# A change to a kernel

A Trainium2 kernel in raw Bass. Each change is traced through the code before it is run; then its result is given, and at the end why.

## The inputs

From the reference program:

~~~python
D_MODEL = 1024
BATCH = 1
SEQ = 256
DEPTH = 1
DEC_BATCH = 8
DEC_SEQ = 16
PAST_LEN = 128
CHUNK = 64
D_MIX = D_MODEL
D_RET = D_MIX // 2
D_CONV = D_MIX - D_RET
N_RET_HEADS = 4
HEAD_DIM = D_RET // N_RET_HEADS
CONV_W = 3
N_EXPERTS = 32
TOP_K = 4
D_FF = D_MODEL
SWIGLU_LIMIT = 7.0
SWIGLU_ALPHA = 1.702
ROPE_BASE = 10000.0
LN_EPS = 1e-5
GN_EPS = 1e-5
MOE_BLOCK = 128
DEEPNORM_ALPHA = (2.0 * DEPTH) ** 0.25
DEEPNORM_BETA = (8.0 * DEPTH) ** -0.25
D_IN_PROJ = 4 * D_RET + 3 * D_CONV
kernel_name = "hybrid_retention_shortconv_moe_step"
_drawn_inputs = setup_inputs
def setup_inputs(seed: int = 0) -> dict:
    key = jax.random.key(seed)
    ks = jax.random.split(key, 24)
    f32 = jnp.float32
    nrm = lambda k, shape, scale: jax.random.normal(k, shape, f32) * scale
    return {
        "x_prompt": nrm(ks[0], (BATCH, SEQ, D_MODEL), 1.0),
        "x_sample": nrm(ks[1], (DEC_BATCH, DEC_SEQ, D_MODEL), 1.0),
        "state_retention": nrm(ks[2], (DEPTH, DEC_BATCH, N_RET_HEADS, HEAD_DIM, HEAD_DIM), 0.3),
        "state_conv": nrm(ks[3], (DEPTH, DEC_BATCH, CONV_W - 1, D_CONV), 1.0),
        "w_in": nrm(ks[4], (DEPTH, D_MODEL, D_IN_PROJ), D_MODEL ** -0.5),
        "beta_ret": 1.0 + nrm(ks[5], (DEPTH, D_RET), 0.02),
        "beta_conv": 1.0 + nrm(ks[6], (DEPTH, D_CONV), 0.02),
        "conv_w": nrm(ks[7], (DEPTH, CONV_W, D_CONV), CONV_W ** -0.5),
        "conv_b": nrm(ks[8], (DEPTH, D_CONV), 0.02),
        "w_out": nrm(ks[9], (DEPTH, D_MIX, D_MODEL), D_MIX ** -0.5 * DEEPNORM_BETA),
        "ln1_g": 1.0 + nrm(ks[10], (DEPTH, D_MODEL), 0.02),
        "ln1_b": nrm(ks[11], (DEPTH, D_MODEL), 0.02),
        "w_router": nrm(ks[12], (DEPTH, D_MODEL, N_EXPERTS), D_MODEL ** -0.5),
        "b_router": nrm(ks[13], (DEPTH, N_EXPERTS), 0.01),
        "w_gu": nrm(ks[14], (DEPTH, N_EXPERTS, D_MODEL, 2 * D_FF), D_MODEL ** -0.5),
        "b_gu": nrm(ks[15], (DEPTH, N_EXPERTS, 2 * D_FF), 0.01),
        "w_down": nrm(ks[16], (DEPTH, N_EXPERTS, D_FF, D_MODEL), D_FF ** -0.5 * DEEPNORM_BETA),
        "b_down": nrm(ks[17], (DEPTH, N_EXPERTS, D_MODEL), 0.01),
        "ln2_g": 1.0 + nrm(ks[18], (DEPTH, D_MODEL), 0.02),
        "ln2_b": nrm(ks[19], (DEPTH, D_MODEL), 0.02),
    }
def setup_inputs(seed=0):
    import zlib
    import numpy as np
    out = dict(_drawn_inputs(seed))
    spreads = {}
    factors = {'beta_ret': 4.618,
     'beta_conv': 3.648,
     'conv_b': 3.727,
     'b_router': 3.477,
     'b_gu': 8.0,
     'b_down': 8.0,
     'ln2_g': 2.895,
     'ln2_b': 2.841}
    for name, (base, spread) in spreads.items():
        noise = np.random.default_rng([zlib.crc32(name.encode()), seed]).standard_normal(out[name].shape)
        drawn = base * np.exp(spread * noise) if base else spread * noise
        out[name] = __import__('jax').numpy.asarray(drawn.astype(out[name].dtype))
    for name, factor in factors.items():
        out[name] = (out[name] * factor).astype(out[name].dtype)
    return out
~~~

## The kernel

This version passes the check below. Parts that the changes do not touch are left out, as marked.

~~~python
import math
from contextlib import ExitStack
import numpy as np
import concourse.bass as bass
from concourse import mybir
F32 = mybir.dt.float32
BF16 = mybir.dt.bfloat16
F32R = mybir.dt.float32r
I32 = mybir.dt.int32
U32 = mybir.dt.uint32
ALU = mybir.AluOpType
ACT = mybir.ActivationFunctionType
# ... lines 13 to 15 left out
SEQ, STREAMS, STEP = 256, 8, 16
PAST = 128
T = SEQ + STREAMS * STEP
NT = T // 128
PT = SEQ // 128
DR = 512
H, HD = 4, 128
# ... lines 23 to 40 left out
IN_COLS = [0, DR, 2 * DR, 3 * DR, 4 * DR + DC, 4 * DR + 2 * DC, 4 * DR]
IN_PIECES = 2 * len(IN_COLS)
PARTS = 2
OUT_PIECES = 4
MIX_PIECES = IN_PIECES + OUT_PIECES
GU_PIECES, DN_PIECES = 8, 4
PAIR_PIECES = 2 * (GU_PIECES + DN_PIECES)
SIDE = tuple(range(WIDE, WIDE + 4))
FIRST_FILLS = PAIR_PIECES - len(SIDE)
OLD_ROOMS = WIDE - RING + 1
CW = SEQ + 2 + STREAMS * (STEP + 2)
ZW = CW - 2
C_ID, C_IOTA, C_TRI, C_BM, C_TRIR, C_EC, C_SEL, C_OV, C_THR, C_HALF = np.cumsum(
    [0, 128, 1 + SLOTS, 128, 8, 96, 1, 32, OV, MORE]).tolist()
C_W = C_HALF + OV // 4
M_COS, M_SIN, M_QD, M_KD = np.cumsum([0, NT * 64, NT * 64, H * STEP]).tolist()
M_W = M_KD + NT * H
def constants():
    c = np.zeros((128, C_W), np.float32)
    p = np.arange(128)
# ... lines 61 to 67 stand in the diff
    c[:, C_OV:C_OV + OV] = np.arange(OV)
    c[:, C_THR:C_THR + MORE] = SLOTS * np.arange(1, MORE + 1)
    c[:, C_HALF:] = 4 * np.arange(OV // 4)
    gamma = 1.0 - 2.0 ** (-5.0 - np.arange(H))
    lg = np.log(gamma)
    m = np.zeros((128, M_W), np.float32)
    pos = np.stack([p, 128 + p, PAST + p % STEP], 1).astype(np.float32)
    inv = (np.float32(10000.0) ** (-np.arange(0, HD, 2, dtype=np.float32) / np.float32(HD))).astype(np.float32)
    ang = (pos[:, :, None] * inv).astype(np.float32)
    m[:, M_COS:M_SIN] = np.cos(ang).reshape(128, -1)
    m[:, M_SIN:M_QD] = np.sin(ang).reshape(128, -1)
    m[:, M_QD:M_KD] = np.exp(lg[:, None] * (np.arange(STEP) + 1.0)).reshape(1, -1)
    scale = HD ** -0.5
    left = np.stack([255 - p, 127 - p, STEP - 1 - p % STEP], 1)
    m[:, M_KD:] = (np.exp(lg * left[:, :, None]) * scale).reshape(128, -1)
    d = np.zeros((128, H, 4, 128))
    diff = p[None, :] - p[:, None]
    same = (p[None, :] // STEP) == (p[:, None] // STEP)
    for h in range(H):
        near = np.where(diff >= 0, np.exp(lg[h] * np.maximum(diff, 0)), 0.0)
# ... lines 88 to 91 left out
    return c, m, (d * scale).reshape(128, H * 512).astype(np.float32), np.exp(lg * STEP)
def build(nc, x_tok, x_t, s_ret, conv_in, w_in, w_out, chan, beta_ret, ln1, ln2, w_router, b_router,
          w_gu, b_gu, w_down, b_down, consts, mconsts, dmask, y_out, retp_out, rets_out, conv_out):
    carry = constants()[3]
    es = ExitStack()
    with es:
        def sb(name, shape, dt=F32, ctx=es):
            return ctx.enter_context(nc.sbuf_tensor(name, shape, dt))
        def sem(name):
            return es.enter_context(nc.semaphore(name))
        with ExitStack() as early:
            w_parts = sb("w_parts", [128, PARTS, 2, PW // 2], F32R, early)
        ring = sb("ring", [128, RING, PW])
        with ExitStack() as early:
            x_lo = sb("x_lo", [128, KC, T], F32R, early)
        xy = sb("xy", [128, NT, D])
        hid = sb("hid", [128, NT, D])
        lnp = sb("lnp", [128, 2, D])
        cst = sb("cst", [128, C_W])
        biasp = sb("biasp", [3 * E, 3 * D], BF16)
        sel_all = sb("sel_all", [3 * E, NB])
        rank_all = sb("rank_all", [128, NT, NB])
        gate_all = sb("gate_all", [128, NT, NB])
        etab = sb("etab", [1, OV], I32)
        ntab = sb("ntab", [1, 2], I32)
        stat = sb("stat", [128, NT, 2, 6])
        mv = sb("mv", [128, NT, 2])
        veps = sb("veps", [128, NT])
        rstd = sb("rstd", [128, NT])
        shift = sb("shift", [128, NT])
        minus_half = sb("minus_half", [128, 16])
        ident = cst[:, C_ID:C_ID + 128]
        bank = [es.enter_context(nc.psum_tensor(f"bank{i}", [128, 512], F32)) for i in range(8)]
        mix = ExitStack()
        with ExitStack() as early:
            x_hi = sb("x_hi", [128, KC, T], F32R, early)
        xt = sb("xt", [128, KC, T], ctx=mix)
        qkt = sb("qkt", [128, 2 * H, T], ctx=mix)
        qo = sb("qo", [128, NT, DR], ctx=mix)
        gg = sb("gg", [128, NT, DR], ctx=mix)
        vv = sb("vv", [128, NT, DR], ctx=mix)
        zu = sb("zu", [128, CT * (ZW + CW)], ctx=mix)
        st0 = sb("st0", [128, H, STREAMS * HD], ctx=mix)
        kk = sb("kk", [128, NT, DR], ctx=mix)
        tmp = sb("tmp", [128, 2, DR], ctx=mix)
        mcst = sb("mcst", [128, M_W], ctx=mix)
        z = zu[:, 0:CT * ZW].rearrange("p (c n) -> p c n", c=CT)
        u = zu[:, CT * ZW:].rearrange("p (c n) -> p c n", c=CT)
        bias32 = zu[0:3 * E, 0:3 * D]
        chn = sb("chn", [128, CT, 5], ctx=mix)
        btr = sb("btr", [128, H], ctx=mix)
        cin = sb("cin", [128, CT, STREAMS, 2], ctx=mix)
        ust = sb("ust", [128, CT, 2 + 2 * STREAMS], ctx=mix)
        gst = sb("gst", [128, NT, H, 6], ctx=mix)
        gmv = sb("gmv", [128, NT, H, 2], ctx=mix)
        gve = sb("gve", [128, NT, H], ctx=mix)
# ... lines 148 to 154 left out
        room = vv[:, :, :].rearrange("p a b -> p (a b)")
        cut = [0]
        def carve(words):
            cut[0] += words
            assert cut[0] <= NT * DR
# ... lines 160 to 170 left out
        qmask = hflat[:, H * 512:H * 512 + 1024]
        dm = lnp[:, :, :].rearrange("p a b -> p (a b)")
        qT, kT = qkt[:, 0:H, :], qkt[:, H:2 * H, :]
# ... lines 174 to 185 left out
        with ExitStack() as gap:
            over_q = sb("over_q", [128, PW], ctx=gap)
            sb("kept_free", [128, (KC + 2 * H) * T + 2 * NT * DR - (4 * D + 3 * T + SLOTS + 3 * 512) - PW], ctx=gap)
            sb("kept_router", [128, NT * DR], ctx=gap)
# ... lines 190 to 209 left out
        qm_ready, qm_used = sem("qm_ready"), sem("qm_used")
# ... lines 211 to 213 left out
        vm_ready, sts_mm, sts_out = sem("vm_ready"), sem("sts_mm"), sem("sts_out")
# ... lines 215 to 257 left out
        block = es.enter_context(nc.Block())
        @block.sync
        def _(sp):
# ... lines 261 to 277 left out
            def expert_piece(j, ea, eb, dst):
                if j < 2 * GU_PIECES:
                    e, k = (ea, eb)[j // GU_PIECES], (j % GU_PIECES) * 128
                    return sp.dma_start(dst.unsqueeze(1), w_gu[bass.ds(e, 1), k:k + 128, :]
# ... lines 282 to 335 left out
            for t in (1, 0, 2):
                for n in range(2):
# ... lines 338 to 341 left out
                    o = slice(n * 512, (n + 1) * 512)
# ... lines 343 to 346 left out
        def _(pe):
# ... lines 348 to 376 left out
            def tok_proj(group, banks):
                proj(group, NT, tok_mm, lambda t, x, w: (bank[banks[t]][:, :], x[:, t * 128:(t + 1) * 128], w))
# ... lines 379 to 401 left out
            for n, (src, b) in enumerate(((qo, 0), (qo, 1), (qo, 2), (kk, 7), (kk, 6), (kk, 0))):
# ... lines 403 to 407 left out
                mm.then_inc(qk_t, 1)
            def banks_after_g(c):
                if c < NT:
                    pe.wait_ge(g_out, c + 1)
                else:
                    pe.wait_ge(qk_t_out, 5)
            chan_proj(4, banks_after_g)
            pe.wait_ge(qk_t_out, 6)
            for h, b in enumerate((0, 1, 2, 7)):
                pe.matmul(bank[b][:, 0:256], kT[:, h, 0:128], qT[:, h, 0:256], start=True, stop=True)
                pe.matmul(bank[b][:, 256:384], kT[:, h, 128:256], qT[:, h, 128:256], start=True, stop=True)
                pe.matmul(bank[b][:, 384:512], kT[:, h, 256:384], qT[:, h, 256:384], start=True, stop=True)\
                    .then_inc(score_mm, 1)
            pe.wait_ge(c_out, CT)
            chan_proj(5)
            pe.wait_ge(score_out, H)
            pe.wait_ge(st_in, 16 * H)
            for h in range(H):
                o = slice(h * 128, (h + 1) * 128)
                s = scores[:, h, :]
# ... lines 428 to 438 stand in the diff
                o = slice(h * 128, (h + 1) * 128)
                pe.matmul(bank[7][:, o], kk[:, 0, o], vv[:, 0, o], start=True, stop=False)
                mm = pe.matmul(bank[7][:, o], kk[:, 1, o], vv[:, 1, o], start=False, stop=True)
            mm.then_inc(stp_mm, 1)
            pe.wait_ge(u_out, CT)
            chan_proj(6)
            pe.wait_ge(o_ready_m, NT)
            pe.wait_ge(stp_out, 1)
            for h, b in enumerate((0, 1, 2, 7)):
                for t in range(NT):
# ... lines 449 to 462 stand in the diff
            tr_banks = (0, 1)
            def wout(t, n, between={}):
                for c in range(KC):
                    if (t, n) == (0, 0) and c < H:
                        pe.wait_ge(o_t_out, c + 1)
                    if (t, n, c) == (0, 0, H):
                        pe.wait_ge(conv_ready, CT)
                    if c in between:
                        between[c]()
                    w = room(mixer_room(IN_PIECES + c // 2)).rearrange("p (k n) -> p k n", n=D)
                    mm = pe.matmul(bank[mix_banks[t][n]][:, :], qkt[:, c, t * 128:(t + 1) * 128],
                                   w[:, c % 2, n * 512:(n + 1) * 512], start=(c == 0), stop=(c == KC - 1))
                    if (t, n) == (NT - 1, 1) and c % 2 == 1:
                        mm.then_inc(piece_used, 1)
                if (t, n) != (NT - 1, 1):
                    mm.then_inc(mix_mm, 1)
            def transpose_h(t):
                if t:
                    pe.wait_ge(h_t_out, 2 * t)
# ... lines 482 to 498 left out
            def ranks(t):
                for q in range(t):
                    pe.matmul(bank[2][:, t * E:(t + 1) * E], ones, msk[:, q, :], start=(q == 0), stop=False)
                mm = pe.matmul(bank[2][:, t * E:(t + 1) * E], cst[:, C_TRI:C_TRI + 128], msk[:, t, :],
                               start=(t == 0), stop=True)
                mm.then_inc(rank_mm, 1)
            def early_ranks():
                pe.wait_ge(mask_ready, 2)
                ranks(0)
                ranks(1)
            def gather_first(t, chunks):
                for c in chunks:
                    mm = pe.matmul(bank[6 + c // 4][:, (c % 4) * 128:(c % 4 + 1) * 128],
                                   hid[:, t, c * 128:(c + 1) * 128], onehot[:, t, :],
                                   start=(t == 0 and c % 4 == 0), stop=(t == NT - 1), skip_group_check=True)
                    if t == NT - 1 and c % 4 == 3:
                        mm.then_inc(gathered if c == KC - 1 else gathered_low, 1)
            def gate_up_bias(a):
                for n in range(2):
                    for hf in range(2):
                        pe.matmul(bank[2 * a + n][64 * hf:64 * hf + 64, :], sel[:, a, :],
                                  biasp[:, n * FF + hf * 512:n * FF + (hf + 1) * 512], start=True, stop=False)
            wout(0, 0)
            streams(0)
            wout(0, 1)
            streams(1)
            wout(1, 0)
            streams(2)
            wout(1, 1)
            streams(3)
            pe.wait_ge(router_in, 32)
            transpose_h(0)
            wout(2, 0)
            pe.wait_ge(sts_out, 2 * H)
            logits(0)
            transpose_h(1)
            wout(2, 1, {2: lambda: logits(1), 6: early_ranks})
            pe.wait_ge(first_slots, 1)
            gather_first(0, range(KC))
            gather_first(1, range(5))
            transpose_h(2)
            gather_first(1, range(5, 7))
            logits(2)
            gather_first(1, range(7, KC))
            pe.wait_ge(sel_ready, 1)
            gate_up_bias(0)
            pe.wait_ge(mask_ready, 3)
            ranks(2)
            pe.wait_ge(first_slots, 2)
            gather_first(2, range(KC))
            def count():
                pe.wait_ge(counts_in, 1)
                pe.matmul(bank[4][0:3 * E, 0:1], msk3, ones[:, 0:1], start=True, stop=True).then_inc(cnt_mm, 1)
            def count_before():
                pe.wait_ge(more_ready, 1)
                pe.matmul(bank[4][0:3 * E, 1:2], cst[0:E, C_TRIR:C_TRIR + 96], ovt[0:E, 0:1], start=True, stop=True)
                pe.matmul(bank[4][0:1, 2:3], ovt[0:E, 0:1], ones[0:E, 0:1], start=True, stop=True)\
# ... lines 556 to 565 left out
            def overflow_tables():
# ... lines 567 to 570 left out
                for t in range(NT):
                    o = slice(t * OV, (t + 1) * OV)
# ... lines 573 to 575 left out
                pe.matmul(bank[7][0:1, NT * OV:(NT + 1) * OV], cst[0:E, C_EC:C_EC + 1], oh, start=True, stop=True)\
# ... lines 577 to 702 left out
        def _(act):
            for k in range(4):
                act.dma_start(x_landed[:, k, :], x_t[k * 128:(k + 1) * 128, :]).then_inc(first_in[k], 16)
            act.dma_start(cst[:, :], consts).then_inc(cst_in, 16)
            act.dma_start(mcst[:, :], mconsts).then_inc(mcst_in, 16)
# ... lines 708 to 710 left out
            def load_states(*heads):
                for h in heads:
                    act.dma_start(st0[:, h, :].rearrange("p (b e) -> p b e", b=STREAMS),
# ... lines 714 to 750 left out
            act.dma_start(br[:, :], b_router.rearrange("(a n) -> a n", a=1).to_broadcast([128, E]))\
                .then_inc(router_in, 16)
            high_parts(11, 12, 13)
            for t in range(NT):
                tok_done(act, 2, t)
                act.copy(vv[:, t, :], bank[t][:, :]).then_inc(v_out, 1)
# ... lines 757 to 760 left out
            for n, (dst, b) in enumerate(((qT, 0), (qT, 1), (qT, 2), (kT, 7), (kT, 6), (kT, 0))):
# ... lines 762 to 769 left out
                chan_done(act, 4, c)
                act.copy(z[:, c, 0:T], bank[3 + c][:, 0:T]).then_inc(c_out, 1)
            high_parts(*range(21, 26))
            act.wait_ge(score_out, H)
            for n in range(2):
                act.dma_start(lnp[:, n, :], ln1[n:n + 1, :].to_broadcast([128, D])).then_inc(ln1_in, 16)
            act.wait_ge(stp_mm, 1)
            act.wait_ge(qk_t_out, 6)
            act.copy(kk[:, 0, :], bank[7][:, :]).then_inc(stp_out, 1)
            act.wait_ge(stp_out, 1)
            act.dma_start(retp_out.rearrange("h d e -> d h e"), kk[:, 0, :].rearrange("p (h e) -> p h e", h=H))\
                .then_inc(retp_stored, 16)
            act.wait_ge(ust_out, 2)
            act.dma_start(conv_out, ust[:, :, :]).then_inc(conv_stored, 16)
            high_parts(26, 27)
            act.wait_ge(piece_used, IN_PIECES)
            act.dma_start(xy[:, :, :], x_tok.rearrange("(t p) n -> p t n", p=128)).then_inc(x_in, 16)
            act.wait_ge(chan_in, 48)
            for h, b in enumerate((0, 1, 2, 7)):
                act.wait_ge(o_t, h + 1)
                act.activation(qkt[:, h, :], bank[b][:, 0:T], ACT.Copy, scale=btr[:, h:h + 1])\
                    .then_inc(o_t_out, 1)
            def store_states(h):
                act.wait_ge(sts_out, 2 * h + 2)
                act.dma_start(rets_out[:, h].rearrange("b d e -> d b e"),
                              st0[:, h, :].rearrange("p (b e) -> p b e", b=STREAMS)).then_inc(rets_stored[h], 16)
            store_states(0)
            store_states(1)
            for t in range(NT):
                if t == 0:
                    store_states(2)
                    store_states(3)
                for n in range(2 if t < NT - 1 else 1):
                    act.wait_ge(h_t, 2 * t + n + 1)
                    act.copy(xt[:, 4 * n:4 * n + 4, t * 128:(t + 1) * 128],
                             bank[n][:, :].rearrange("p (k n) -> p k n", k=4)).then_inc(h_t_out, 1)
                act.wait_ge(nm_ready, t + 1)
                act.activation(ex[:, t, :], lg[:, t, :], ACT.Exp, bias=nm1[:, t:t + 1]).then_inc(exp_ready, 1)
            act.wait_ge(gathered_low, 1)
            act.copy(xg[:, 0:4, :].rearrange("p k n -> p (k n)"), bank[6][:, :]).then_inc(xg_ready, 1)
            def copy_gates(n):
                act.wait_ge(gt_mm, n)
                act.copy(gt[:, :], bank[5][:, 0:T]).then_inc(gt_ready, 1)
            def pair(p, first=False, last=False):
                if first:
                    copy_gates(1)
                for a in range(2):
# ... lines 817 to 824 left out
                for a in range(2):
                    act.wait_ge(piece_used, PAIR_PIECES * p + MIX_PIECES + 2 * GU_PIECES + DN_PIECES * (a + 1))
                    if first and a == 0:
                        for n in range(2):
                            act.dma_start(lnp[:, n, :], ln2[n:n + 1, :].to_broadcast([128, D])).then_inc(ln2_in, 16)
# ... lines 830 to 846 left out
                act.activation(xy[:, 0, n * 512:(n + 1) * 512], bank[last_banks[n]][:, :], ACT.Identity,
                               scale=rstd[:, 0:1], bias=shift[:, 0:1]).then_inc(y_scaled, 1)
        @block.gpsimd
        def _(pool):
            pool.memset(minus_half[:, :], -0.5).then_inc(pool_ready, 1)
            pool.wait_ge(pool_ready, 1)
            def low_parts(*halves):
                for n in halves:
                    i, h = n // 2, n % 2
                    pool.wait_ge(w_hi_ready, n - 1)
                    w = room(mixer_room(i))[:, h * (PW // 2):(h + 1) * (PW // 2)]
                    pool.tensor_tensor(w_parts[:, n % PARTS, 1, :], w, w_parts[:, n % PARTS, 0, :].bitcast(F32),
                                       ALU.subtract).then_inc(w_lo_ready, 1)
            low_parts(*range(2, 8))
            pool.wait_ge(x_lo_ready, KC)
            pool.wait_ge(piece_used, 1)
            pool.memset(qmask, 0.0).then_inc(pool_ready, 1)
            low_parts(*range(8, 26))
            for t in range(NT):
                pool.wait_ge(gn_var, t + 1)
# ... lines 867 to 879 stand in the diff
                pool.tensor_tensor(rstd[:, n:n + 1], veps[:, n:n + 1], minus_half[:, 0:1], ALU.pow)\
                    .then_inc(ln_rstd, 1)
# ... lines 882 to 893 stand in the diff
            for n in range(2):
                pool.wait_ge(y_scaled, n + 1)
                o = slice(n * 512, (n + 1) * 512)
                pool.tensor_tensor(xy[:, 0, o], xy[:, 0, o], lnp[:, 0, o], ALU.mult).then_inc(y_gained, 1)
                row_rstd(NT + 1 + n)
                pool.wait_ge(y_gained, n + 1)
                pool.tensor_tensor(xy[:, 0, o], xy[:, 0, o], lnp[:, 1, o], ALU.add).then_inc(y_pool, 1)
        @block.vector
        def _(dve):
            chain = [0]
            def link(ins):
                chain[0] += 1
                ins.then_inc(dve_step, 1)
                dve.wait_ge(dve_step, chain[0])
            for k in range(KC):
                dve.wait_ge(x_hi_ready, k + 1)
                dve.tensor_tensor(x_lo[:, k, :], x_landed[:, k, :], x_hi[:, k, :].bitcast(F32), ALU.subtract)\
                    .then_inc(x_lo_ready, 1)
            dve.wait_ge(mcst_in, 16)
            for n, (dst, b) in enumerate(((qo, 0), (qo, 1), (qo, 2), (kk, 3), (kk, 4), (kk, 5))):
                t = n % NT
                cos = mcst[:, M_COS + 64 * t:M_COS + 64 * t + 64].unsqueeze(1)
                sin = mcst[:, M_SIN + 64 * t:M_SIN + 64 * t + 64].unsqueeze(1)
                src = bank[b][:, :].rearrange("p (h s d) -> p h s d", s=2, d=64)
                out = dst[:, t, :].rearrange("p (h s d) -> p h s d", s=2, d=64)
                pc = tmp[:, 0, :].rearrange("p (h s d) -> p h s d", s=2, d=64)
                ps = tmp[:, 1, :].rearrange("p (h s d) -> p h s d", s=2, d=64)
                tok_done(dve, n // NT, t)
                dve.tensor_tensor(tmp[:, 0, :].rearrange("p (a d) -> p a d", d=64),
                                  bank[b][:, :].rearrange("p (a d) -> p a d", d=64),
                                  cos.to_broadcast([128, 8, 64]), ALU.mult)
                for s in range(2):
                    ins = dve.tensor_tensor(ps[:, :, s, :], src[:, :, 1 - s, :], sin.to_broadcast([128, H, 64]), ALU.mult)
                link(ins)
                dve.tensor_tensor(out[:, :, 0, :], pc[:, :, 0, :], ps[:, :, 0, :], ALU.subtract)
                ins = dve.tensor_tensor(out[:, :, 1, :], pc[:, :, 1, :], ps[:, :, 1, :], ALU.add)
                ins.then_inc(rotated, 1)
                dve.wait_ge(rotated, n + 1)
            for t in range(NT):
                dve.wait_ge(g_sig, t + 1)
                dve.tensor_tensor(gg[:, t, :], gg[:, t, :], bank[3 + t][:, :], ALU.mult).then_inc(g_out, 1)
            dve.wait_ge(bias_in, 96)
            link(dve.tensor_copy(biasp[:, :], bias32))
            for n in (1, 2):
                for m in range(n, 3):
                    r = slice(E * m, E * (m + 1))
                    ins = dve.tensor_tensor(bias32[r, :], bias32[r, :], biasp[r, :], ALU.subtract)
                    link(ins)
                    ins = dve.tensor_copy(biasp[r, :], bias32[r, :])
                    if n < m:
                        link(ins)
            ins.then_inc(bias_split, 1)
            dve.wait_ge(dm_in, 16)
            dve.wait_ge(pool_ready, 2)
            for h, b in enumerate((0, 1, 2, 7)):
                dve.wait_ge(score_mm, h + 1)
# ... lines 950 to 964 stand in the diff
            dve.memset(u[:, :, 0:2], 0.0)
            dve.tensor_copy(sview[:, :, :, 0:2], cin[:, :, :, :])
            for c in range(CT):
                chan_done(dve, 5, c)
                b = bank[3 + c]
                dve.tensor_tensor(u[:, c, 2:SEQ + 2], b[:, 0:SEQ], z[:, c, 0:SEQ], ALU.mult)
# ... lines 971 to 978 stand in the diff
                .then_inc(ust_out, 1)
            dve.wait_ge(qk_t_out, 6)
            for t in range(NT):
                ins = dve.tensor_tensor(kk[:, t, :].rearrange("p (h d) -> p h d", h=H),
                                        kk[:, t, :].rearrange("p (h d) -> p h d", h=H),
                                        mcst[:, M_KD + t * H:M_KD + (t + 1) * H].unsqueeze(2)
                                        .to_broadcast([128, H, HD]), ALU.mult)
            ins.then_inc(kd_ready, 1)
            dve.wait_ge(qm_used, H)
            for t in range(NT):
                for h in range(H):
                    ins = dve.bn_stats(gst[:, t, h, :], bank[t][:, h * 128:(h + 1) * 128])
                link(ins)
                for h in range(H):
                    ins = dve.bn_aggr(gmv[:, t, h, :], gst[:, t, h, :])
                link(ins)
                dve.tensor_scalar_add(gve[:, t, :], gmv[:, t, :, 1], EPS).then_inc(gn_var, 1)
            for t in range(NT):
                dve.wait_ge(gn_rstd, t + 1)
                for h in range(H):
                    ins = dve.tensor_scalar(qo[:, t, h * 128:(h + 1) * 128], bank[t][:, h * 128:(h + 1) * 128],
                                            gmv[:, t, h, 0:1], grs[:, t, h:h + 1], ALU.subtract, ALU.mult)
                ins.then_inc(o_free, 1)
                dve.wait_ge(o_free, t + 1)
                dve.tensor_tensor(qo[:, t, :], qo[:, t, :], gg[:, t, :], ALU.mult).then_inc(o_ready_m, 1)
            for c in range(CT):
                ins = dve.tensor_scalar(z[:, c, :], u[:, c, 0:ZW], chn[:, c, 0:1], chn[:, c, 3:4], ALU.mult, ALU.add)
            for tap in (1, 2):
                link(ins)
                for c in range(CT):
                    ins = dve.scalar_tensor_tensor(z[:, c, :], u[:, c, tap:tap + ZW], chn[:, c, tap:tap + 1],
                                             z[:, c, :], ALU.mult, ALU.add)
            link(ins)
            for c in range(CT):
                chan_done(dve, 6, c)
                b = bank[3 + c]
                dve.scalar_tensor_tensor(qkt[:, H + c, 0:SEQ], b[:, 0:SEQ], chn[:, c, 4:5], z[:, c, 0:SEQ],
                                         ALU.mult, ALU.mult)
                zs = z[:, c, SEQ + 2:SEQ + 2 + (STREAMS - 1) * (STEP + 2) + STEP]
                zs = bass.AP(tensor=zs.tensor, offset=zs.offset,
                             ap=[list(zs.ap[0]), [STEP + 2, STREAMS], [1, STEP]])
                dve.scalar_tensor_tensor(qkt[:, H + c, SEQ:T].rearrange("p (b i) -> p b i", b=STREAMS),
                                         b[:, SEQ:T].rearrange("p (b i) -> p b i", b=STREAMS), chn[:, c, 4:5],
                                         zs, ALU.mult, ALU.mult).then_inc(conv_ready, 1)
            dve.wait_ge(st_in, 16 * H)
            def new_states(h):
# ... lines 1025 to 1033 stand in the diff
            mix_banks = ((0, 1), (2, 7), (3, 4))
            def residual(t, n):
                b, o = bank[mix_banks[t][n]], slice(n * 512, (n + 1) * 512)
                if (t, n) != (NT - 1, 1):
                    dve.wait_ge(mix_mm, 2 * t + n + 1)
                else:
                    dve.wait_ge(piece_used, MIX_PIECES)
                link(dve.scalar_tensor_tensor(b[:, :], xy[:, t, o], ALPHA, b[:, :], ALU.mult, ALU.add))
                ins = dve.bn_stats(stat[:, t, n, :], b[:, :])
                if n == 1:
                    link(ins)
            def first_norm(t):
                for n in range(2):
                    b, o = bank[mix_banks[t][n]], slice(n * 512, (n + 1) * 512)
                    ins = dve.scalar_tensor_tensor(b[:, :], b[:, :], mv[:, t, 0:1], lnp[:, 0, o],
                                                   ALU.subtract, ALU.mult)
                    if n == 1:
                        link(ins)
                dve.wait_ge(ln_rstd, t + 1)
                for n in range(2):
                    b, o = bank[mix_banks[t][n]], slice(n * 512, (n + 1) * 512)
                    dve.scalar_tensor_tensor(hid[:, t, o], b[:, :], rstd[:, t:t + 1], lnp[:, 1, o],
                                             ALU.mult, ALU.add).then_inc(h_ready, 1)
            iota = cst[:, C_IOTA:C_IOTA + E]
            def choose(t):
                dve.wait_ge(logit_mm, t + 1)
                dve.tensor_tensor(lg[:, t, :], bank[5][:, t * E:(t + 1) * E], br[:, :], ALU.add).then_inc(lg_out, 1)
                dve.wait_ge(lg_out, t + 1)
                link(dve.max(m8[:, t, :], lg[:, t, :]))
                dve.tensor_scalar(nm1[:, t:t + 1], m8[:, t, 0:1], -1.0, None, ALU.mult).then_inc(nm_ready, 1)
# ... lines 1064 to 1069 left out
            def softmax(t):
                dve.wait_ge(exp_ready, t + 1)
                link(dve.tensor_tensor(ex[:, t, :], ex[:, t, :], msk[:, t, :], ALU.mult))
                link(dve.reduce_sum(gs[:, t, 0:1], ex[:, t, :], AXX))
                link(dve.reciprocal(gs[:, t, 1:2], gs[:, t, 0:1]))
                dve.tensor_scalar(gate_all[:, t, 0:E], ex[:, t, :], gs[:, t, 1:2], None, ALU.mult)\
                    .then_inc(gates_out, 1)
            def first_pair_slots(t0, t1):
                dve.wait_ge(rank_mm, t1)
                n = t1 - t0
                link(dve.scalar_tensor_tensor(rank_all[:, t0:t1, 0:E], bank[2][:, t0 * E:t1 * E]
                                              .rearrange("p (t e) -> p t e", t=n), 1.0, msk[:, t0:t1, :],
                                              ALU.add, ALU.mult))
                dve.tensor_tensor(onehot[:, t0:t1, :].rearrange("p t (a s) -> p t a s", a=2),
                                  cst[:, C_IOTA + 1:C_IOTA + 1 + SLOTS].unsqueeze(1).unsqueeze(1)
                                  .to_broadcast([128, n, 2, SLOTS]),
                                  rank_all[:, t0:t1, 0:2].unsqueeze(3).to_broadcast([128, n, 2, SLOTS]),
                                  ALU.is_equal).then_inc(first_slots, 1)
            def rows_of(n):
                dve.tensor_copy(sel[:, :, :], sel_all[:, bass.ds(2 * n, 2)].unsqueeze(2)
                                .to_broadcast([3 * E, 2, SLOTS])).then_inc(sel_ready, 1)
            dve.wait_ge(x_in, 16)
            dve.wait_ge(ln1_in, 32)
            dve.wait_ge(router_in, 32)
            residual(0, 0)
            new_states(0)
            residual(0, 1)
            row_stats(0, 1)
            new_states(1)
            first_norm(0)
            residual(1, 0)
            new_states(2)
            residual(1, 1)
            row_stats(1, 2)
            new_states(3)
            link(dve.memset(ones, 1.0))
            first_norm(1)
            choose(0)
            residual(2, 0)
            choose(1)
            dve.wait_ge(conv_ready, CT)
            first_pair_slots(0, 2)
            residual(2, 1)
            row_stats(2, 3)
            first_norm(2)
            dve.wait_ge(h_t, 2 * NT)
            dve.tensor_copy(xt[:, 4:8, 256:384], bank[1][:, :].rearrange("p (k n) -> p k n", k=4)).then_inc(h_t_out_v, 1)
            link(dve.tensor_copy(sel_all[:, 0:E], cst[0:3 * E, C_SEL:C_SEL + E]))
            rows_of(0)
            choose(2)
            first_pair_slots(2, 3)
            dve.wait_ge(gathered, 1)
            dve.tensor_copy(xg[:, 4:8, :].rearrange("p k n -> p (k n)"), bank[7][:, :]).then_inc(xg_ready_v, 1)
            for t in range(NT):
                softmax(t)
            m3 = msk3.rearrange("p (r e) -> p r e", r=3)
            link(dve.tensor_tensor(msk3[:, 0:E], msk[:, 0, :], msk[:, 1, :], ALU.add))
            link(dve.tensor_tensor(msk3[:, 0:E], msk3[:, 0:E], msk[:, 2, :], ALU.add))
            dve.tensor_copy(m3[:, 1:3, :], m3[:, 0:1, :].to_broadcast([128, 2, E])).then_inc(counts_in, 1)
# ... lines 1129 to 1131 left out
            rows = slice(0, 3 * E)
            def more_blocks():
                dve.wait_ge(cnt_mm, 1)
                link(dve.tensor_copy(cnt, bank[4][rows, 0:1]))
                link(dve.tensor_scalar(thr_w, cst[rows, C_THR:C_THR + MORE], cnt, None, ALU.is_lt))
                dve.reduce_sum(more, thr_w, AXX).then_inc(more_ready, 1)
            def overflow_blocks():
# ... lines 1139 to 1141 left out
                link(dve.tensor_tensor(end, cum, more, ALU.add))
                orow = cst[rows, C_OV:C_OV + OV]
                dve.tensor_scalar(ws, orow, cum, None, ALU.is_ge)
                link(dve.tensor_scalar(wq, orow, end, None, ALU.is_lt))
                link(dve.tensor_tensor(oh, ws, wq, ALU.mult))
                link(dve.tensor_scalar(ws, orow, cum, -float(SLOTS), ALU.subtract, ALU.mult))
                link(dve.scalar_tensor_tensor(off, ws, -float(SLOTS), oh, ALU.add, ALU.mult))
                dve.tensor_copy(sel_all[:, E:E + OV], oh).then_inc(ov_ready, 1)
                link(dve.tensor_scalar(half[:, 2:], cst[0:1, C_HALF:C_W], half[:, 0:1], None, ALU.is_lt))
                link(dve.reduce_sum(half[:, 1:2], half[:, 2:], AXX))
                dve.tensor_scalar(ntab[:, 0:1], half[:, 1:2], float(E // 4 - 1), None, ALU.add)
# ... lines 1153 to 1159 left out
            def gated_slots(n):
                og4 = onehot_g[:, :, :].rearrange("p t (a s) -> p t a s", a=2)
                gate = gate_all[:, :, bass.ds(2 * n, 2)].unsqueeze(3).to_broadcast([128, NT, 2, SLOTS])
                dve.tensor_tensor(og4, onehot[:, :, :].rearrange("p t (a s) -> p t a s", a=2), gate, ALU.mult)\
                    .then_inc(onehot_ready, 1)
            def slots_of(n):
                iota4 = cst[:, C_IOTA + 1:C_IOTA + 1 + SLOTS].unsqueeze(1).unsqueeze(1).to_broadcast([128, NT, 2, SLOTS])
                rank = rank_all[:, :, bass.ds(2 * n, 2)].unsqueeze(3).to_broadcast([128, NT, 2, SLOTS])
# ... lines 1168 to 1171 left out
            def pair(p, first=False, last=False):
# ... lines 1173 to 1176 left out
                for a in range(2):
# ... lines 1178 to 1184 left out
                    dve.scalar_tensor_tensor(up_c[:, :], up_c[:, :], 1.0, gate_c[:, :], ALU.add, ALU.mult)\
# ... lines 1186 to 1188 left out
                    dve.tensor_tensor(act_h[:, a, :], up_c[:, :], sig[:, :], ALU.mult).then_inc(act_ready, 1)
# ... lines 1190 to 1202 left out
                for i in range(2 * NT):
                    t, hf = i // 2, i % 2
                    o = slice(hf * 512, (hf + 1) * 512)
# ... lines 1206 to 1208 left out
                    if first:
                        dve.scalar_tensor_tensor(xy[:, t, o], hid[:, t, o], ALPHA, bank[2 + i % 3][:, :],
                                                 ALU.mult, ALU.add).then_inc(y_added, 1)
                    else:
                        dve.tensor_tensor(xy[:, t, o], xy[:, t, o], bank[2 + i % 3][:, :], ALU.add)\
# ... lines 1214 to 1227 left out
            def shift_0():
                dve.wait_ge(ln_rstd, NT + 1)
                dve.scalar_tensor_tensor(shift[:, 0:1], mv[:, 0, 0:1], -1.0, rstd[:, 0:1], ALU.mult, ALU.mult)\
                    .then_inc(y_shift, 1)
            def centre(t):
                for n in range(2):
                    b = bank[last_banks[2 * t + n]]
                    dve.scalar_tensor_tensor(b[:, :], b[:, :], mv[:, t, 0:1], lnp[:, 0, n * 512:(n + 1) * 512],
                                             ALU.subtract, ALU.mult).then_inc(y_centred, 1)
            def finish(t):
                dve.wait_ge(ln_rstd, NT + t + 1)
                for n in range(2):
                    o = slice(n * 512, (n + 1) * 512)
                    dve.wait_ge(y_centred, 2 * (t - 1) + n + 1)
                    dve.scalar_tensor_tensor(xy[:, t, o], bank[last_banks[2 * t + n]][:, :], rstd[:, t:t + 1],
                                             lnp[:, 1, o], ALU.mult, ALU.add).then_inc(y_done, 1)
# ... lines 1244 to 1251 left out
def kernel(x_prompt, x_sample, state_retention, state_conv, w_in, beta_ret, beta_conv, conv_w, conv_b, w_out,
# ... lines 1253 to 1256 left out
    x = np.concatenate([np.asarray(x_prompt).reshape(SEQ, D), np.asarray(x_sample).reshape(STREAMS * STEP, D)])
# ... lines 1258 to 1260 left out
    arrays = {
        "x_tok": a(x), "x_t": a(x.T), "s_ret": a(np.asarray(state_retention)[0]),
        "conv_in": a(np.asarray(state_conv)[0].reshape(STREAMS, 2, CT, 128).transpose(3, 2, 0, 1)),
# ... lines 1264 to 1272 left out
    outs = {"y": (T, D), "retp": (H, HD, HD), "rets": (STREAMS, H, HD, HD), "convs": (128, CT, 2 + 2 * STREAMS)}
# ... lines 1274 to 1278 left out
    y, conv = r["y"], r["convs"].transpose(2, 1, 0).reshape(2 + 2 * STREAMS, DC)
    return (y[:SEQ].reshape(1, SEQ, D), y[SEQ:].reshape(STREAMS, STEP, D),
            r["retp"].reshape(1, 1, H, HD, HD), a(conv[:2]).reshape(1, 1, 2, DC),
            r["rets"].reshape(1, STREAMS, H, HD, HD), a(conv[2:]).reshape(1, STREAMS, 2, DC))
~~~

## The check

Each version is built for the chip and then run in the instruction-level simulator with its race detector on. The run must end, and the outputs must be finite and agree with the reference within bounds. A version can fail by a data race, a semaphore race, a deadlock, NaN or inf, wrong values, a read of memory that it has not written, or a refusal by the build. The simulator fills memory that was never written with NaN and refuses most reads of bytes that still belong to an earlier tile.

## Change 1, to the kernel above

~~~diff
--- before.py
+++ after.py
@@ -61,7 +61,7 @@
     c[:, C_ID:C_ID + 128] = np.eye(128)
     c[:, C_IOTA:C_IOTA + 1 + SLOTS] = np.arange(1 + SLOTS)
     c[:, C_TRI:C_TRI + 128] = p[:, None] < p[None, :]
-    c[:, C_BM:C_BM + 8] = (p[:, None] // STEP) == np.arange(8)
+    c[:, C_BM:C_BM + 2] = (p[:, None] // STEP) % 2 == np.arange(2)
     c[:, C_TRIR:C_TRIR + 96] = p[:, None] < (np.arange(96) % E)[None, :]
     c[:, C_EC] = p
     c[:, C_SEL:C_SEL + E] = (p[:, None] % E) == np.arange(E)
@@ -428,11 +428,14 @@
                 mm = pe.matmul(bank[0][:, o], s[:, 0:128], vv[:, 0, o], start=True, stop=True)
                 pe.matmul(bank[1][:, o], s[:, 128:256], vv[:, 0, o], start=True, stop=False)
                 pe.matmul(bank[1][:, o], s[:, 256:384], vv[:, 1, o], start=False, stop=True)
-                pe.matmul(bank[2][:, o], s[:, 384:512], vv[:, 2, o], start=True, stop=False)
+                pe.matmul(bank[2][:, o], s[:, 384:512], vv[:, 2, o], start=True, stop=False, skip_group_check=True)
                 pe.wait_ge(qm_ready, h + 1)
-                for b in range(STREAMS):
-                    mm = pe.matmul(bank[2][:, o], qmask[:, b * 128:(b + 1) * 128],
-                                   st0[:, h, b * HD:(b + 1) * HD], start=False, stop=(b == STREAMS - 1))
+                for r in range(2):
+                    for j in range(4):
+                        b = 2 * j + r
+                        mm = pe.matmul(bank[2][32 * j:32 * j + 32, o], qmask[:, (8 * h + b) * 32:(8 * h + b + 1) * 32],
+                                       st0[:, h, b * HD:(b + 1) * HD], start=False, stop=(r == 1),
+                                       skip_group_check=True)
                 mm.then_inc(qm_used, 1)
             pe.wait_ge(kd_ready, 1)
             for h in range(H):
@@ -449,14 +452,16 @@
                     mm = pe.transpose(bank[b][:, t * 128:(t + 1) * 128], qo[:, t, h * 128:(h + 1) * 128], ident)
                 mm.then_inc(o_t, 1)
             def streams(h):
-                for n in range(2):
-                    i = 2 * h + n
-                    pe.wait_ge(vm_ready, i + 1)
-                    if i >= 2:
-                        pe.wait_ge(sts_out, i - 1)
-                    mm = pe.matmul(bank[5 + i % 2][:, :], kk[:, 2, h * 128:(h + 1) * 128],
-                                   tmp[:, i % 2, :], start=True, stop=True)
-                    mm.then_inc(sts_mm, 1)
+                if h == 0:
+                    pe.wait_ge(vm_ready, 2)
+                else:
+                    pe.wait_ge(sts_out, 2 * h)
+                for q in range(4):
+                    r = slice(32 * q, 32 * q + 32)
+                    mm = pe.matmul(bank[5 + q % 2][:, (q // 2) * 256:(q // 2 + 1) * 256], kk[r, 2, h * 128:(h + 1) * 128],
+                                   tmp[r, :, h * 128:(h + 1) * 128], start=True, stop=True)
+                    if q >= 2:
+                        mm.then_inc(sts_mm, 1)
             for i in range(OUT_PIECES):
                 mixer_wait(pe, IN_PIECES + i)
             mix_banks = ((0, 1), (2, 7), (3, 4))
@@ -867,13 +872,8 @@
                 pool.tensor_tensor(grs[:, t, :], gve[:, t, :], minus_half[:, 0:H], ALU.pow).then_inc(gn_rstd, 1)
             low_parts(26, 27)
             def v_streams(i):
-                if i >= 2:
-                    pool.wait_ge(sts_mm, i - 1)
-                h, b0 = i // 2, (i % 2) * 4
-                pool.tensor_tensor(tmp[:, i % 2, :].rearrange("p (b e) -> p b e", b=4),
-                                   vv[:, 2, h * 128:(h + 1) * 128].unsqueeze(1).to_broadcast([128, 4, HD]),
-                                   cst[:, C_BM + b0:C_BM + b0 + 4].unsqueeze(2).to_broadcast([128, 4, HD]), ALU.mult)\
-                    .then_inc(vm_ready, 1)
+                pool.tensor_tensor(tmp[:, i, :], vv[:, 2, :], cst[:, C_BM + i:C_BM + i + 1].to_broadcast([128, DR]),
+                                   ALU.mult).then_inc(vm_ready, 1)
             def row_rstd(t):
                 pool.wait_ge(ln_var, t + 1)
                 n = t % NT
@@ -882,12 +882,9 @@
             pool.wait_ge(cst_in, 16)
             pool.wait_ge(v_out, NT)
             pool.wait_ge(rotated, 2 * NT)
-            for i in range(4):
+            for i in range(2):
                 v_streams(i)
-            row_rstd(0)
-            for i in range(4, 2 * H):
-                v_streams(i)
-            for t in range(1, NT):
+            for t in range(NT):
                 row_rstd(t)
             row_rstd(NT)
             pool.wait_ge(ln2_in, 32)
@@ -950,15 +947,14 @@
                 dve.tensor_tensor(scores[:, h, :], bank[b][:, :], dm[:, h * 512:(h + 1) * 512], ALU.mult)\
                     .then_inc(score_out, 1)
             def q_slabs(h):
-                if h:
-                    dve.wait_ge(qm_used, h)
-                flat = qmask.rearrange("p (b c) -> p b c", b=STREAMS)
+                flat = qmask[:, h * 256:(h + 1) * 256]
                 for_b = bass.AP(tensor=flat.tensor, offset=flat.offset,
-                                ap=[list(flat.ap[0]), [128 + STEP, STREAMS], [1, STEP]])
-                dve.tensor_tensor(for_b, qT[:, h, SEQ:].rearrange("p (b i) -> p b i", b=STREAMS),
-                                  mcst[:, M_QD + h * STEP:M_QD + (h + 1) * STEP].unsqueeze(1)
-                                  .to_broadcast([128, STREAMS, STEP]), ALU.mult).then_inc(qm_ready, 1)
-            q_slabs(0)
+                                ap=[list(flat.ap[0]), [64, STREAMS // 2], [32 + STEP, 2], [1, STEP]])
+                dve.tensor_tensor(for_b, qT[:, h, SEQ:].rearrange("p (j r i) -> p j r i", r=2, i=STEP),
+                                  mcst[:, M_QD + h * STEP:M_QD + (h + 1) * STEP].unsqueeze(1).unsqueeze(1)
+                                  .to_broadcast([128, STREAMS // 2, 2, STEP]), ALU.mult).then_inc(qm_ready, 1)
+            for h in range(H):
+                q_slabs(h)
             dve.wait_ge(chan_in, 48)
             dve.wait_ge(bias_split, 1)
             sview = u[:, :, SEQ + 2:].rearrange("p c (b i) -> p c b i", b=STREAMS)
@@ -971,8 +967,6 @@
                 dve.tensor_tensor(sview[:, c, :, 2:], b[:, SEQ:T].rearrange("p (b i) -> p b i", b=STREAMS),
                                   z[:, c, SEQ:T].rearrange("p (b i) -> p b i", b=STREAMS), ALU.mult)\
                     .then_inc(u_out, 1)
-            for h in range(1, H):
-                q_slabs(h)
             dve.wait_ge(u_out, CT)
             dve.tensor_copy(ust[:, :, 0:2], u[:, :, SEQ:SEQ + 2]).then_inc(ust_out, 1)
             dve.tensor_copy(ust[:, :, 2:].rearrange("p c (b r) -> p c b r", r=2), sview[:, :, :, STEP:])\
@@ -1025,9 +1019,9 @@
                 for n in range(2):
                     i = 2 * h + n
                     dve.wait_ge(sts_mm, i + 1)
-                    o = slice(n * 512, (n + 1) * 512)
-                    dve.scalar_tensor_tensor(st0[:, h, o], st0[:, h, o], float(carry[h]), bank[5 + i % 2][:, :],
-                                             ALU.mult, ALU.add).then_inc(sts_out, 1)
+                    own = st0[:, h, :].rearrange("p (q m e) -> p q m e", q=2, m=2)[:, :, n, :]
+                    dve.scalar_tensor_tensor(own, own, float(carry[h]), bank[5 + n][:, :]
+                                             .rearrange("p (q e) -> p q e", q=2), ALU.mult, ALU.add).then_inc(sts_out, 1)
             def row_stats(t, count):
                 link(dve.bn_aggr(mv[:, t, :], stat[:, t, :, :].rearrange("p a b -> p (a b)")))
                 dve.tensor_scalar_add(veps[:, t:t + 1], mv[:, t, 1:2], EPS).then_inc(ln_var, 1)
~~~

### Trace

1. The hunks in order.
 - `constants()`: `C_BM` holds two parity columns instead of eight.
 - PE scores: the state product goes to 32-partition slices of `bank[2]`, using 32-column slabs of `qmask`.
 - `streams(h)`: four K=32 matmuls into banks 5 and 6 replace two K=128 matmuls, with new waits on `vm_ready` and `sts_out`.
 - Pool `v_streams`: two whole-row products into `tmp`, and the `sts_mm` wait is gone.
 - Pool main: two calls, then `row_rstd(0..2)`.
 - DVE `q_slabs`: new pattern, all four heads at once, no `qm_used` wait. The later loop over h=1..3 is removed.
 - `new_states`: reads bank `5 + n` into alternate 256-column parts of `st0`.

2. Mask. In `(p[:, None] // STEP) % 2 == np.arange(2)`, `%` binds before `==`. Partitions 0-15 give column 0 and 16-31 give column 1; partitions 112-127 have 7 % 2 = 1, column 1. Pool reads `C_BM + i` for i = 0, 1, both written, after `cst_in` 16. Whether omitted lines use the other six columns is not visible.

3. Slab layout. `qmask` is 1024 columns and head h starts at 256h. The AP reaches 64j + 48r + i. PE reads slab (8h+b)*32 with b = 2j+r, so inside the head it starts at 64j + 32r.
 - j=0, r=0: data at 0..15 of slab 0..31.
 - j=0, r=1: data at 48..63, slab 32..63, so slab columns 16..31.
 - Last, h=3, j=3, r=1: 768+192+48 = 1008..1023, slab 992..1023.
 Slab column r*16+i maps to output partition 32j+16r+i = 16b+i, the token of stream b. The other half is zero from `pool.memset(qmask, 0.0)`, which `dve.wait_ge(pool_ready, 2)` covers.

4. Does dropping `dve.wait_ge(qm_used, h)` expose a write after read? The four heads write disjoint 256-column ranges, so no slab is rewritten. The later `hid[:, 2, :]` write in `first_norm(2)` stands after `dve.wait_ge(qm_used, H)`. The reads of `qT` follow `score_mm`, whose PE producer came after `qk_t_out` 6. These orders hold.

5. Accumulation in `bank[2]`. For each head the score matmul with `start=True` covers 128 partitions of column block o, setting the bits in all four quadrants. Eight matmuls without start then add, two per quadrant (r=0 and r=1). Head h+1's start clears bits over the whole bank but not data, and head h is complete. All these matmuls have K=128, so only the column tile differs. The PSUM page of the Trainium skill says different column tiles may write one bank on disjoint partitions at the same time. The last matmul increments `qm_used`, and matmuls complete in program order. Values and order are sound.

6. Pool operands. `tmp[:, i, :]` is [128, 512], `vv[:, 2, :]` is [128, 512], and the mask is [128, 1] broadcast. All are in SBUF, hence legal. Writes follow `rotated` 2*NT and `v_out` NT. Both products finish before `vm_ready` reaches 2, which PE awaits at h=0. Later heads only read `tmp`, so Pool no longer needs `sts_mm`.

7. Waits over the heads. PE: `wout(0,0)`, `streams(0)` at `vm_ready` 2, `wout(0,1)`, `streams(1)` at `sts_out` 2. DVE reaches `new_states(0)` after `residual(0,0)`, which needs only `mix_mm` 1. `streams(2)` needs `sts_out` 4, from `new_states(1)`, which precedes `first_norm(0)`. `streams(3)` needs 6, from `new_states(2)`, after `residual(1,0)` and `first_norm(0)`. `first_norm(0)` waits for `ln_rstd` 1, and Pool's `row_rstd(0)` no longer stands behind a wait of Pool's own on `sts_mm`. No cycle is found.

8. State values. In `streams(h)`, q selects tokens 32q..32q+31, streams 2q and 2q+1. The moving operand `tmp[r, :, h*128:(h+1)*128]` is [32, 2, 128], 256 columns, parity 0 first.
 - q=0: bank 5, columns 0-255, streams 0 and 1.
 - q=1: bank 6, columns 0-255, streams 2 and 3.
 - q=2: bank 5, columns 256-511, streams 4 and 5.
 - q=3: bank 6, columns 256-511, streams 6 and 7.
 `own` for n=0 takes `st0` columns 0-255 and 512-767, streams 0, 1, 4, 5. For n=1 it takes the other two parts. The mapping matches.

9. Is DVE's read apart from PE's writes? The increments are on q=2 (bank 5) and q=3 (bank 6). For n=0 DVE waits for 2h+1, when q=2 has completed and therefore q=0 too. q=3 may still be writing, but only bank 6. The next head's q=0 waits for `sts_out` 2h+2. DVE and PE never meet in a bank.

10. What about PE against itself? The stationary operand is `kk[r, 2, ...]` with r = 0-31, 32-63, 64-95, 96-127, so the four matmuls sit in row tiles 0, 32, 64 and 96. All have M=128 and write all four quadrants.
 - h=0, q=0: row tile 0 writes bank 5.
 - h=0, q=1: row tile 32 writes bank 6.
 - h=0, q=2: row tile 64 writes bank 5 again.
 - h=0, q=3: row tile 96 writes bank 6 again.
 The only waits are before the loop over q; between q=0 and q=2 there is neither a wait nor a semaphore. The TensorE page of the Trainium skill says row tiles run concurrently, with starts about 4 ns apart, while 256 columns take more than 100 ns to stream. So q=0 is still writing bank 5 when q=2 begins.

11. Does FIFO completion close that? It makes the last semaphore sound, as used in step 9, but does not stop the two write streams overlapping. The PSUM page of the Trainium skill names this case: different row tiles may not access one bank at the same time, software must keep them apart, and such writes of one tiling mode into one bank × quadrant raise the collision. Alternating with `q % 2` separates neighbours only; q=0/q=2 and q=1/q=3 remain, in all four heads. The old version had K=128 matmuls, a single row tile, so this hazard is new.

12. Weighing. The slabs, parity mask, state mapping, `has_written` bits and waits all hold. The one fault is in `streams`: unordered writes of two row tiles into bank 5, and likewise bank 6, met first at h=0, q=2. The numbers would be right if the simulator ran the matmuls one after another, so a pass remains possible should its detector not treat row tiles as concurrent. The forecast is a PSUM bank conflict.

Verdict before the run: it fails with a data race (chance of passing: 36 in 100).

### Result

The version failed with a data race.

~~~text
PsumBankConflict: PSUM bank conflict (core 0): PE WRITE(bank5) and the earlier PE WRITE(bank5) both use PSUM bank 5, partitions 0-31, and nothing orders them: the earlier instruction is PE instruction #665 and engine PE is only synchronized with PE instructions through #656. PSUM collision: two Tensor Engine matmuls from different row tiles (stationary operands at SBUF partitions 0 and 64, tiling mode 32x128) write the same PSUM bank quadrant (partitions 0-127 and 0-127) without ordering. The PE array runs different row tiles of one tiling mode concurrently; on trn2 this is NRT error 1004 (PSUM_COLLISION) at 4 or more fp32 columns per matmul and silently wrong sums at 1-2 columns.
Prior Instruction I-1833 :  PE Matmult wait:S[vm_ready]>=2 out=[dt.float32@bank5_set:[[512, 128], [1, 256]]] in=[dt.float32@tmp_set:[[1024, 32], [512, 2], [1, 128]], dt.float32@kk_set+1024:[[1536, 32], [1, 128]]] start_tensor_calc=True stop_tensor_calc=True tile_size=(32, 128) tile_position=(0, 0) 
Current Instruction I-1835 :  PE Matmult out=[dt.float32@bank5_set+256:[[512, 128], [1, 256]]] in=[dt.float32@tmp_set+65536:[[1024, 32], [512, 2], [1, 128]], dt.float32@kk_set+99328:[[1536, 32], [1, 128]]] start_tensor_calc=True stop_tensor_calc=True tile_size=(32, 128) tile_position=(64, 0)  update:S[sts_mm]++1
~~~

## Trying a fix

Steps 10 and 11 found it: I-1833 is q=0 (row tile 0), I-1835 is q=2 (row tile 64), both on `bank5`. PE must wait for completion between the two tile pairs; a semaphore on q=1 covers q=0/q=2 and q=1/q=3 in every head.

~~~diff
--- before.py
+++ after.py
@@ -213,4 +213,5 @@
         kd_ready, stp_mm, stp_out = sem("kd_ready"), sem("stp_mm"), sem("stp_out")
         vm_ready, sts_mm, sts_out = sem("vm_ready"), sem("sts_mm"), sem("sts_out")
+        sts_low = sem("sts_low")
         ust_out = sem("ust_out")
         o_t, o_t_out = sem("o_t"), sem("o_t_out")
@@ -458,7 +459,11 @@
                     pe.wait_ge(sts_out, 2 * h)
                 for q in range(4):
+                    if q == 2:
+                        pe.wait_ge(sts_low, h + 1)
                     r = slice(32 * q, 32 * q + 32)
                     mm = pe.matmul(bank[5 + q % 2][:, (q // 2) * 256:(q // 2 + 1) * 256], kk[r, 2, h * 128:(h + 1) * 128],
                                    tmp[r, :, h * 128:(h + 1) * 128], start=True, stop=True)
+                    if q == 1:
+                        mm.then_inc(sts_low, 1)
                     if q >= 2:
                         mm.then_inc(sts_mm, 1)
~~~

Matmuls complete in order, so the increment on q=1 also reports q=0, and q=2 and q=3 start only after both. Each head adds one count, awaited as `h + 1`; the producer precedes the wait, so no deadlock arises, and `sts_mm` keeps its counts. The patch needs one more semaphore. The main risk is a fault later in change 1 that the stop at I-1835 hid, such as a value error, though the trace's mapping in step 8 holds. Chance of passing: 86 in 100.

The patched version passed the check.

The run confirms that one completion wait per head between q=1 and q=2 clears the reported conflict, and that the stop hid no later fault that the check finds; the patched version was not run on a chip. The patch cures the fault. It makes q=2 wait for q=1 as well, though q=1 writes another bank. The bank 6 pair was never reported on its own.

## Why change 1 failed

The rule comes from the message and the PSUM page named in step 11: two matmuls from different row tiles of one tiling mode may not write one bank quadrant unordered. Before the change both matmuls of a head had K=128, one row tile, so queue order was enough.

A chip would meet the fault too: the page reports error 1004 measured for such writes at 4 or more fp32 columns, and these have 256.

The trace in hindsight. Steps 10 and 11 decided it: they name the pair that the message reports. Step 12's doubt, whether the detector treats row tiles as concurrent, is settled by the message.

Step 2 left open whether omitted lines use the six dropped `C_BM` columns; the patched version keeps the two-column mask and passes, so the checked outputs do not depend on them. It also leaves the slabs, the `bank[2]` accumulation and the state mapping as change 1 has them, so its run bears out the values of steps 3, 5 and 8 and finds no cycle in the waits of step 7.

To carry over. When matmuls take their operands from different partition slices and so run in different row tiles, as after a split of K=128 into K=32, list the row tile, bank and quadrants of each. Two writes from different row tiles of one tiling mode that share a bank and a quadrant need a wait for completion or an explicit drain between them, and this holds for every such pair, not only for neighbours in the loop.
